# A change to a kernel

A Trainium2 kernel in raw Bass. Each change is traced through the code before it is run; then its result is given, and at the end why.

## The inputs

From the reference program:

~~~python
D_MODEL = 2048
BATCH = 1
SEQ = 256
DEPTH = 1
ATTN_WIDTH = D_MODEL // 2
ATTN_HEAD_DIM = 128
ATTN_HEADS = ATTN_WIDTH // ATTN_HEAD_DIM
DILATED_BRANCHES = ((128, 1), (512, 4), (2048, 16))
ROPE_THETA = 500000.0
ROPE_DIM = ATTN_HEAD_DIM // 4
HG_WIDTH = D_MODEL - ATTN_WIDTH
HG_EXPAND = 128
HG_HEADS = HG_WIDTH // HG_EXPAND
HG_CHUNK = 64
MIX_WIDTH = ATTN_WIDTH + HG_WIDTH
IN_COLS = 3 * ATTN_WIDTH + 4 * HG_WIDTH
D_FF = 4 * D_MODEL
N_MOD = 6
EPS = 1e-6
N_MIXERS = 3
SB_HEADS = 16
SB_HEAD_DIM = D_MODEL // SB_HEADS
SB_WIDTH = SB_HEADS * SB_HEAD_DIM
Q_BLOCK = 128
GM_CHUNK = 128
GM_GROUPS = 16
GM_WIDTH = D_MODEL
GM_GROUP_DIM = GM_WIDTH // GM_GROUPS
SSD_INNER = 2 * D_MODEL
SSD_HEAD_DIM = 64
SSD_HEADS = SSD_INNER // SSD_HEAD_DIM
SSD_GROUPS = 8
SSD_HPG = SSD_HEADS // SSD_GROUPS
SSD_STATE = 128
SSD_CONV = 4
SSD_CHUNK = 128
SSD_CONV_DIM = SSD_INNER + 2 * SSD_GROUPS * SSD_STATE
SSD_PROJ = SSD_INNER + SSD_CONV_DIM + SSD_HEADS
def setup_inputs(seed=0):
    out = dict(first_inputs(seed))
    for name, value in second_inputs(seed + 1).items():
        if name != "x":
            out[name + "_2"] = value
    return out
def setup_inputs(seed=0):
    import zlib
    import numpy as np
    out = dict(_drawn_inputs(seed))
    spreads = {}
    factors = {'norm1_w': 4.108,
     'q_norm_w': 8.0,
     'k_norm_w': 8.0,
     'attn_out_norm_w': 4.353,
     'hg_lb_logits': 6.899,
     'hg_norm_w': 6.569,
     'norm_mix_g_2': 4.396,
     'norm_mlp_g_2': 3.654,
     'sb_q_norm_g_2': 8.0,
     'sb_k_norm_g_2': 8.0}
    for name, (base, spread) in spreads.items():
        noise = np.random.default_rng([zlib.crc32(name.encode()), seed]).standard_normal(out[name].shape)
        drawn = base * np.exp(spread * noise) if base else spread * noise
        out[name] = __import__('jax').numpy.asarray(drawn.astype(out[name].dtype))
    for name, factor in factors.items():
        out[name] = (out[name] * factor).astype(out[name].dtype)
    return out
~~~

## The kernel

This version passes the check below. Parts that the changes do not touch are left out, as marked.

~~~python
from contextlib import ExitStack
import concourse.bass as bass
import numpy as np
from concourse import mybir
F32 = mybir.dt.float32
F32R = mybir.dt.float32r
I32 = mybir.dt.int32
U8 = mybir.dt.uint8
ALU = mybir.AluOpType
ACT = mybir.ActivationFunctionType
AX_X = mybir.AxisListType.X
P = 128
S, D = 256, 2048
T = S // P
KT = D // P
NC_ = 512
CH = 4
HD = 128
GH = NC_ // HD
AW = D // 2
# ... lines 21 to 23 left out
HALF = HD // 8
THETA = 500000.0
NEG = -1e30
SCALE = float(HD) ** -0.5
HG_GROUPS, AT_GROUPS, SB_GROUPS = HW // NC_, AW // NC_, D // NC_
PROJ0 = 0
OUT0 = PROJ0 + 4 * HG_GROUPS + 3 * AT_GROUPS
MLP0 = OUT0 + D // NC_
# ... lines 32 to 38 left out
SHIFT1, SCALE1, GATE1, SHIFT2, SCALE2, GATE2 = range(6)
ADA_BLOCKS = 4 * D // NC_
OUT_EARLY, WO_EARLY = 9, 9
ADA_EARLY = ADA_BLOCKS - D // NC_
ADA_SLOTS = 4 * ADA_EARLY
OUT_ORDER = WO_ORDER = [(b, k) for b in range(3) for k in (0, 1, 2)] + [(b, 3) for b in range(3)] + [(3, k) for k in range(4)]
HG1_SLOT = CH * (OUT0 - 4)
LEVEL_SLOTS = (range(HG1_SLOT, HG1_SLOT + 12),)
def ada_pieces(slot):
    def before(x):
        return 3 * x // 2 if x <= CH * 3 else 3 * CH * 3 // 2 + 2 * (x - CH * 3) - sum(v < x for r in LEVEL_SLOTS for v in r)
    last = 2 * ADA_SLOTS
# ... lines 51 to 57 stand in the diff
PIECES_BEFORE = {0: 0, 1: 4, 2: 6}
MIX_JOBS = 2 + HG_GROUPS + 2 * AT_GROUPS
POWER_OF = {0: 1, 1: 2 + 2 * AT_GROUPS, 2: MIX_JOBS + 1, 3: MIX_JOBS + 2, 5: MIX_JOBS + 3 + 2 * SB_GROUPS}
LEVELS = (1, 2, 4, 8, 16)
WIDTHS = (0, 1, 2, 4, 8, 16, 32, 64, 128)
NFINE = 1 + len(LEVELS)
NLV = len(WIDTHS)
def build(nc, a, out):
    ctx = ExitStack()
    with ctx:
        def sb(name, shape, dt=F32, c=ctx):
            return c.enter_context(nc.sbuf_tensor(name, shape, dt))
        def sem(name):
            return ctx.enter_context(nc.semaphore(name))
        X = sb("X", [P, T, D])
        to_line_a = sb("to_line_a", [P, 96])
        A_hi, A_lo = sb("A_hi", [P, KT, S], F32R), sb("A_lo", [P, KT, S], F32R)
# ... lines 75 to 83 left out
        mod = sb("mod", [P, 6, KT])
        g1, g2, gmix, zero_c, one_c = (sb(n, [P, KT]) for n in ("g1", "g2", "gmix", "zero_c", "one_c"))
# ... lines 86 to 89 left out
        ssq, rstd, mhalf = sb("ssq", [P, 8]), sb("rstd", [P, 8]), sb("mhalf", [P, 8])
        ssq_blocks = sb("ssq_blocks", [P, D // NC_, T])
# ... lines 92 to 100 left out
        QN, KN, VN, GN = (sb(n, [P, T, NC_], c=over) for n in ("QN", "KN", "VN", "GN"))
        qT, bT, kT, E0 = (sb(n, [P, GH, S], c=over) for n in ("qT", "bT", "kT", "E0"))
        AM = sb("AM", [P, 3, GH, P], c=over)
        over.close()
        start = ExitStack()
        MS = sb("MS", [P, 2, D], c=start)
# ... lines 107 to 109 left out
        ACC = sb("ACC", [P, T, D])
        RE, SQ = sb("RE", [P, T, NC_]), sb("SQ", [P, T, NC_])
        gate_w = sb("gate_w", [P, 2, D])
        SEL = sb("SEL", [P, 7 * 32])
        ada_ring = X[:, :, :].rearrange("p t (h n) -> p (t h) n", n=2 * NC_)
# ... lines 115 to 118 left out
        PS = ctx.enter_context(nc.psum_tensor("PS", [P, 8, NC_], F32))
        params_in, bcast_in, x_in = sem("params_in"), sem("bcast_in"), sem("x_in")
        sbw_in, w_rdy = sem("sbw_in"), sem("w_rdy")
        raw_in = [sem(f"raw_in{j}") for j in range(CH)]
        hi_rdy, lo_rdy, chunk_done = sem("hi_rdy"), sem("lo_rdy"), sem("chunk_done")
        pool_const, dve_const, act_const, pe_const = (sem(n) for n in ("pool_const", "dve_const", "act_const", "pe_const"))
        ada_in = [sem(f"ada_in{j}") for j in range(CH)]
        ada_used, ada_sum, arg_rdy = sem("ada_used"), sem("ada_sum"), sem("arg_rdy")
        ring_in = [sem(f"ring_in{j}") for j in range(CH)]
        parts_rdy = sem("parts_rdy")
        gate_w_in, gate_w_used = [sem(f"gate_w_in{i}") for i in range(2)], sem("gate_w_used")
        ring_used, sel_rdy, mod_mm, mod_rdy = (sem(n) for n in ("ring_used", "sel_rdy", "mod_mm", "mod_rdy"))
        sum_rdy, rstd_rdy = sem("sum_rdy"), sem("rstd_rdy")
        y_rdy, x_block, row_rdy = sem("y_rdy"), sem("x_block"), sem("row_rdy")
        g_rdy, a_tr, a_hi, a_lo = sem("g_rdy"), sem("a_tr"), sem("a_hi"), sem("a_lo")
        pair_read = [sem(f"pair_read{i}") for i in range(3)]
        gate_diag, gate_mm, gate_rdy = sem("gate_diag"), sem("gate_mm"), sem("gate_rdy")
        relu_rdy, sq_rdy, h_tr, h_hi, h_lo, acc_read = (sem(n) for n in ("relu_rdy", "sq_rdy", "h_tr", "h_hi", "h_lo", "acc_read"))
        q_sig, f_rdy, g_sig, lv_wide = (sem(n) for n in ("q_sig", "f_rdy", "g_sig", "lv_wide"))
        hg_tr, lv_rdy, lv_mm, lv_cp = (sem(n) for n in ("hg_tr", "lv_rdy", "lv_mm", "lv_cp"))
        o_mm, o_sq, o_out = sem("o_mm"), sem("o_sq"), sem("o_out")
# ... lines 140 to 146 stand in the diff
        def mix_part(j):
            return {"steps": (2 * j, 2 * j + 1), "first": 2 * j, "banks": MIX_BANKS[j]}
        def bank(i, lo=0, hi=NC_):
            return PS[:, i, lo:hi]
        def heads_t(tile, i):
            return tile[:, 2 * i:2 * i + 2, :].rearrange("p h s -> p (h s)")
        def split_hi(act, B, j):
            act.wait_ge(raw_in[j], 16 * (B + 1))
            if not isinstance(B, int) or B >= 1:
                act.wait_ge(chunk_done, 4 * (B - 1) + j + 1)
            act.activation(w_hi[:, j, :, :], raw[:, j, :, :], ACT.Copy).then_inc(hi_rdy, 1)
        def split_lo(dve, B, j):
# ... lines 159 to 165 stand in the diff
                    h, l = hi(k, t), lo(k, t)
                    first, last = start and k == 0, stop and k == CH - 1
# ... lines 168 to 181 stand in the diff
            if turned is not None:
                pe.wait_ge(a_lo, KT // 2 * turned + 2 * (j + 1))
            chunk(pe, B, j, pair, lambda k, t: A_hi[:, CH * j + k, P * t:P * t + P],
                  lambda k, t: A_lo[:, CH * j + k, P * t:P * t + P], j == 0, j == CH - 1)
        def turn_pe(pe, n, src, steps=ALL, first=0, banks=WIDE):
            for pos, i in enumerate(steps):
                if n in PIECES_BEFORE and pos % 2 == 0 and n != 1:
                    pe.wait_ge(y_rdy, PIECES_BEFORE[n] + pos // 2 + 1)
                if pos >= len(banks):
                    pe.wait_ge(a_lo, KT // 2 * n + first + pos - len(banks) + 1)
                for q in range(4):
                    kt, t = 2 * i + q // 2, q % 2
                    mm = pe.transpose(bank(banks[pos % len(banks)], P * q, P * q + P), src[:, t, kt * P:kt * P + P], ident[:, :])
                mm.then_inc(a_tr, 1)
        def block_steps(b):
            return {"steps": (2 * b, 2 * b + 1), "first": 2 * b}
        def normalise(act, src, dst, c):
            for t in range(T):
                cols = slice(NC_ * c, NC_ * c + NC_)
                ins = act.activation(dst[:, t, cols], src[:, t, cols], ACT.Copy, scale=rstd[:, t:t + 1])
            ins.then_inc(y_rdy, 1)
        def columns(i, k):
            return slice(S * k, S * k + S), slice(2 * i + k, 2 * i + k + 1)
        def turn_act(act, n, g, s=None, tmp=None, steps=ALL, first=0, banks=WIDE, norm=None, between=None):
            if norm:
                act.wait_ge(rstd_rdy, POWER_OF[n])
                for c in (0, 1):
                    normalise(act, *norm, c)
            for pos, i in enumerate(steps):
                if norm and pos in (2, 4) and 2 * len(steps) == KT:
                    normalise(act, *norm, pos // 2 + 1)
                act.wait_ge(a_tr, KT // 2 * n + first + pos + 1)
                src, hi = bank(banks[pos % len(banks)]), A_hi[:, 2 * i:2 * i + 2, :].rearrange("p k s -> p (k s)")
                if s is not None and pos >= 2:
                    act.wait_ge(a_lo, KT // 2 * n + first + pos - 1)
                for k in range(2):
                    c, kt = columns(i, k)
                    if s is None:
                        ins = act.activation(hi[:, c], src[:, c], ACT.Copy, scale=g[:, kt])
                    else:
                        act.activation(tmp[:, pos % 2, c], src[:, c], ACT.Identity, bias=s[:, kt], scale=g[:, kt])
                if s is not None:
                    act.drain()
                    ins = act.activation(hi, tmp[:, pos % 2, :], ACT.Copy)
                ins.then_inc(a_hi, 1)
                if between and pos in between:
                    between[pos]()
        def turn_dve(dve, n, g, s=None, tmp=None, steps=ALL, first=0, banks=WIDE, between=None):
            dve.drain()
            for pos, i in enumerate(steps):
                dve.wait_ge(a_hi, KT // 2 * n + first + pos + 1)
                src, hi, lo = (bank(banks[pos % len(banks)]), *(x[:, 2 * i:2 * i + 2, :].rearrange("p k s -> p (k s)")
                                                              for x in (A_hi, A_lo)))
                if s is None:
                    for k in range(2):
                        c, kt = columns(i, k)
                        ins = dve.scalar_tensor_tensor(out=lo[:, c], in0=src[:, c], scalar=g[:, kt], in1=hi[:, c].bitcast(F32),
                                                       op0=ALU.mult, op1=ALU.subtract)
                else:
                    ins = dve.tensor_tensor(lo, tmp[:, pos % 2, :], hi.bitcast(F32), ALU.subtract)
                ins.then_inc(a_lo, 1)
                if between and pos in between:
                    between[pos]()
            dve.drain()
# ... lines 246 to 249 left out
        def rsqrt(dve, w, mul, add, meanwhile=None):
            dve.drain()
            dve.tensor_scalar(ssq[:, 0:w], ssq[:, 0:w], mul, add, ALU.mult, ALU.add).then_inc(sum_rdy, 1)
# ... lines 253 to 258 left out
        def _(sp):
# ... lines 260 to 273 left out
            sp.dma_start(X[:, :, :], a["x"].rearrange("a (t p) d -> p (a t) d", p=P)).then_inc(x_in, 16)
# ... lines 275 to 286 left out
            sp.wait_ge(y_rdy, 4)
# ... lines 288 to 298 left out
            def square(B0, w, order, ada):
                v = w.rearrange("a (j k p) (b n) -> p (a j) k b n", j=CH, p=P, n=NC_)
                for pos, (b, k) in enumerate(order):
# ... lines 302 to 306 left out
                    if ada and pos == 2 * CH - 1:
# ... lines 308 to 311 left out
                        sp.dma_start(X[:, :, :], a["x"].rearrange("a (t p) d -> p (a t) d", p=P)).then_inc(x_in, 16)
            def mlp(M, w1, w2, gates):
# ... lines 314 to 322 left out
                def gate_rows(k, half):
                    if not isinstance(k, int):
                        sp.wait_ge(gate_w_used, k - 1)
                    sp.dma_start(gate_w[:, half, :], ada_g[:, k, GATE2, :]).then_inc(gate_w_in[half], 16)
# ... lines 327 to 356 left out
            for b in range(D // NC_):
                cols = slice(NC_ * b, NC_ * b + NC_)
                sp.wait_ge(acc_read, 4 * 2 * NU + 2 * 2 - 3 + b)
                sp.dma_start(out[:, :, cols].rearrange("a (t p) n -> p (a t) n", p=P), X[:, :, cols]).then_inc(stored, 16)
            sp.wait_ge(stored, 16 * D // NC_)
# ... lines 362 to 373 left out
        def _(pool):
            def const(ins):
                ins.then_inc(pool_const, 1)
# ... lines 377 to 383 left out
            for f in range(HALF):
                ins = pool.memset(invf[:, f:f + 1], float(np.float32(THETA ** (-2.0 * f / (2 * HALF)))))
# ... lines 386 to 397 left out
            def power(i):
                pool.wait_ge(sum_rdy, i + 1)
                pool.tensor_tensor(rstd[:, :], ssq[:, :], mhalf[:, :], ALU.pow).then_inc(rstd_rdy, 1)
# ... lines 401 to 403 left out
            for t in range(T):
                pool.memset(ACC[:, t, :], 0.0).then_inc(acc_read, 1)
            for b in range(D // NC_):
                cols = slice(NC_ * b, NC_ * b + NC_)
# ... lines 408 to 412 left out
                pool.tensor_tensor(X[:, :, cols], X[:, :, cols], ACC[:, :, cols], ALU.add).then_inc(x_block, 1)
# ... lines 414 to 416 left out
        def _(act):
# ... lines 418 to 424 left out
            def hg_own(g, B0, s):
                if s == 4:
                    act.wait_ge(chunk_done, 4 * (B0 + 1))
                    act.activation(KN[:, :, :], PS[:, 0:2, :], ACT.Sigmoid).then_inc(q_sig, 1)
                if s == 8:
                    act.wait_ge(chunk_done, 4 * (B0 + 2))
                    act.wait_ge(pair_read[0], AT_GROUPS + 3 * g + 1)
                    act.activation(KN[:, :, :], PS[:, 2:4, :], ACT.Sigmoid).then_inc(pair_read[1], 1)
                if s == 11:
# ... lines 434 to 440 left out
                    c.then_inc(pair_read[1], 1)
                if s == 12:
                    act.wait_ge(chunk_done, 4 * (B0 + 3))
# ... lines 444 to 447 left out
                    act.activation(VN[:, :, :], PS[:, 0:2, :], ACT.Copy).then_inc(pair_read[0], 1)
                if s == 14:
# ... lines 450 to 454 left out
                    for dst, mul, add, done in ((E0, lb1, lb, f_rdy), (kT, lb1_n, lb1, pair_read[0])):
                        for h in range(GH):
                            hh = GH * g + h
                            ins = act.activation(dst[:, h, :], bank(h // 2, S * (h % 2), S * (h % 2) + S), ACT.Identity,
                                                 bias=add[:, hh:hh + 1], scale=mul[:, hh:hh + 1])
                        ins.then_inc(done, 1)
            def wide_copy(g, l):
# ... lines 462 to 464 left out
                if w == P:
                    ins = act.activation(AM[:, 2, :, :].rearrange("p h s -> p (h s)"), bank(b), ACT.Copy)
                else:
                    for r in range(0, P, 2 * w):
                        ins = act.activation(AM[r:r + w, 0:2, :, r + w:r + 2 * w].rearrange("p r h s -> p (r h) s"),
                                             PS[r:r + w, b:b + 2, :].rearrange("p b (h s) -> p (b h) s", s=P)[:, :, r + w:r + 2 * w],
                                             ACT.Copy)
                ins.then_inc(lv_wide, 1)
            def hg_stage(g, B0, s):
                if s - 1 in range(NFINE, NLV):
                    wide_copy(g, s - 1)
                if s == 0:
                    act.wait_ge(chunk_done, 4 * (B0 + 4))
# ... lines 478 to 483 left out
            def from_pair(dst, p, func, by_row):
                if not by_row:
                    return act.activation(dst[:, :, :], PS[:, 2 * p:2 * p + 2, :], func)
                for t in range(T):
                    ins = act.activation(dst[:, t, :], bank(2 * p + t), func, scale=row_r[:, t:t + 1])
                return ins
            def at_own(n, B0, s, by_row=False):
                if s == 4:
# ... lines 492 to 494 left out
                    act.wait_ge(chunk_done, 4 * (B0 + 1))
                    from_pair(QN, 0, ACT.Square, by_row).then_inc(sq_act, 1)
                if s == 8:
                    act.wait_ge(chunk_done, 4 * (B0 + 2))
                    from_pair(KN, 1, ACT.Square, by_row).then_inc(sq_act, 1)
                if s == 10:
# ... lines 501 to 507 left out
                    c.then_inc(pair_read[0], 1)
                if s == 11:
# ... lines 510 to 512 left out
                    c.then_inc(pair_read[1], 1)
            E0f = E0[:, :, :].rearrange("p h s -> p (h s)")
            AMf = AM[:, :, :, :].rearrange("p r h s -> p (r h s)")
            def at_stage(n, B0, s, stick):
                if s == 0:
                    act.wait_ge(chunk_done, 4 * (B0 + 3))
                    if not isinstance(n, int) or n:
                        act.wait_ge(pv_mm, 4 * n)
                    from_pair(VN, 2, ACT.Copy, stick).then_inc(pair_read[2], 1)
# ... lines 522 to 575 left out
            for pos in range(OUT_EARLY):
# ... lines 577 to 580 left out
                if pos in (2, 4):
                    for b in (pos - 2, pos - 1):
                        gate(b, b, (QN, KN)[b // 2][:, b % 2, :])
            turn_act(act, 1, gmix, **mix_part(3))
            for pos in range(OUT_EARLY, CH * 4):
                split_hi(act, OUT0 + 1 + pos // CH, pos % CH)
            def mlp(m, M):
                def relu(B, U, pair):
                    act.wait_ge(chunk_done, 4 * (B + 1))
                    if not isinstance(U, int) or U:
                        act.wait_ge(sq_rdy, U)
                    if m == 0:
                        act.activation(RE[:, :, :], PS[:, pair:pair + 2, :], ACT.Relu).then_inc(relu_rdy, 1)
                    else:
                        for t in range(T):
                            ins = act.activation(RE[:, t, :], bank(pair + t), ACT.Relu, scale=rstd[:, t:t + 1])
                        ins.then_inc(relu_rdy, 1)
# ... lines 598 to 601 left out
                def turn(U, par):
                    act.wait_ge(h_tr, U + 1)
                    act.activation(H_hi[:, par, :, :].rearrange("p k s -> p (k s)"), PS[:, 6:8, :],
                                   ACT.Copy).then_inc(h_hi, 1)
                def down(B, U, par, end=False):
                    for j in range(CH):
                        if not end:
                            split_hi(act, B + 1, j)
                        if j == 1 and par is not None:
                            turn(U + 1, par)
# ... lines 612 to 616 left out
                for j in range(CH):
                    split_hi(act, M + 2, j)
                    if j == 1:
                        turn(NU * m, 0)
                relu(M + 1, NU * m + 1, 0)
                down(M + 2, NU * m, 1)
                with act.Fori(0, NU // 2 - 1) as i:
                    for e in range(2):
# ... lines 625 to 631 stand in the diff
                if b in (1, 2):
                    split_hi(act, QKV0, b - 1)
            for b in (0, 1):
                turn_act(act, 3, colB[:, RB["nmix"][0]:RB["nmix"][0] + KT], banks=(6, 7) if b else (0, 1), **block_steps(b))
            for b in (2, 3):
                split_hi(act, QKV0, b)
                turn_act(act, 3, colB[:, RB["nmix"][0]:RB["nmix"][0] + KT], banks=(6, 7) if b else (0, 1), **block_steps(b))
            def sb_group(g, first):
# ... lines 640 to 649 left out
            turn_act(act, 4, one_c, steps=LATE4, first=len(EARLY4), banks=NARROW)
            for j in range(CH):
                split_hi(act, WO0 + 3, j)
            for b in range(4):
                split_hi(act, MLP1, b)
                turn_act(act, 5, colB[:, RB["nmlp"][0]:RB["nmlp"][0] + KT], banks=NARROW, **block_steps(b))
            mlp(1, MLP1)
        @block.vector
        def _(dve):
            d = dve.drain
            def root(junk):
                for t in range(T):
                    dve.tensor_tensor_reduce(junk[:, t, :], X[:, t, :], X[:, t, :], 1.0, 0.0, ALU.mult, ALU.add,
                                             ssq[:, t:t + 1])
                rsqrt(dve, T, 1.0 / D, EPS)
            rtf = rt[:, :, :].rearrange("p i n -> p (i n)")
            def block_squares(b, ready=0):
                if ready:
                    dve.wait_ge(x_block, ready)
                for t in range(T):
                    xs = X[:, t, NC_ * b:NC_ * (b + 1)]
                    d()
                    dve.tensor_tensor_reduce(rtf, xs, xs, 1.0, 0.0, ALU.mult, ALU.add, ssq_blocks[:, b, t:t + 1])
            def root_of_blocks():
                d()
                dve.tensor_reduce(ssq[:, 0:T], ssq_blocks[:, :, :].rearrange("p b t -> p t b"), AX_X, ALU.add)
# ... lines 676 to 747 left out
            for h in range(2):
                for k in range(KT):
                    sl = ada_raw[:, k % CH, :]
                    dve.wait_ge(ada_in[k % CH], 16 * (h * (KT // CH) + k // CH + 1))
                    if k == 0:
                        ins = dve.tensor_scalar(MS[:, h, :], sl, sc[:, k:k + 1], None, ALU.mult)
                    else:
                        ins = dve.scalar_tensor_tensor(out=MS[:, h, :], in0=sl, scalar=sc[:, k:k + 1],
                                                       in1=MS[:, h, :], op0=ALU.mult, op1=ALU.add)
                    ins.then_inc(ada_used, 1)
                    dve.wait_ge(ada_used, CH + KT * h + k + 1)
            def modulation(sec0, sec1, b=6):
                n = KT * (sec1 - sec0)
                dve.tensor_tensor(mod[:, sec0:sec1, :].rearrange("p s k -> p (s k)"), bank(b, 0, n),
                                  colA[:, KT * sec0:KT * sec1], ALU.add).then_inc(mod_rdy, 1)
            def scale(g_, sec, nm):
                r0 = RA[nm][0]
                d()
                dve.scalar_tensor_tensor(out=g_[:, :], in0=mod[:, sec, :], scalar=1.0, in1=colA[:, r0:r0 + KT],
                                         op0=ALU.add, op1=ALU.mult).then_inc(g_rdy, 1)
# ... lines 768 to 770 left out
            def ada_collect(n, acc):
# ... lines 772 to 774 left out
                ins = dve.tensor_reduce(ada_part[:, n, :], rtf.rearrange("p (b c) -> p b c", c=32), AX_X, ALU.add)
                if n in (D // NC_ - 1, ADA_EARLY - 1, ADA_BLOCKS - 1):
                    ins.then_inc(parts_rdy, 1)
                d()
            def ada_sums(q):
                k, acc = q % KT, ada_acc[:, q // KT % 2, :, :].rearrange("p c n -> p (c n)")
                dve.wait_ge(ring_in[q % CH], 16 * (q // CH + 1))
                if k == 0:
                    ins = dve.tensor_scalar(acc, ada_ring[:, q % CH, :], sc[:, k:k + 1], None, ALU.mult)
                else:
                    dve.wait_ge(ring_used, q)
                    ins = dve.scalar_tensor_tensor(out=acc, in0=ada_ring[:, q % CH, :], scalar=sc[:, k:k + 1],
                                                   in1=acc, op0=ALU.mult, op1=ALU.add)
                ins.then_inc(ring_used, 1)
            def selector(Z):
# ... lines 790 to 793 left out
                for c in (64, 96):
                    d()
                    ins = dve.tensor_tensor(Z[:, 96:128], Z[:, 96:128], ident[:, c:c + 32], ALU.add)
                ins.then_inc(sel_rdy, 1)
# ... lines 798 to 808 left out
            def hg_own(g, B0, s):
                if s == 5:
                    dve.wait_ge(q_sig, g + 1)
                    dve.scalar_tensor_tensor(out=QN[:, :, :], in0=PS[:, 0:2, :], scalar=SCALE, in1=KN[:, :, :],
                                             op0=ALU.mult, op1=ALU.mult).then_inc(pair_read[0], 1)
                if s == 14:
                    dve.wait_ge(f_rdy, g + 1)
                    dve.wait_ge(pair_read[1], AT_GROUPS + 3 * g + 2)
# ... lines 817 to 822 left out
            def grow(w, g, then):
                half = w // 2
                pair = totals(half, g).rearrange("p (n two) -> p n two", two=2)
# ... lines 826 to 829 left out
                dve.tensor_tensor(k_lo, k_lo, pair[:, :, 1:2].to_broadcast([P, n, half]), ALU.mult).then_inc(then, 1)
                if w < P:
                    dve.tensor_tensor(totals(w, g), pair[:, :, 0], pair[:, :, 1], ALU.mult)
            def hg_stage(g, B0, s):
                if s == 1:
                    dve.wait_ge(g_sig, g + 1)
                    dve.tensor_tensor(GN[:, :, :], PS[:, 2:4, :], GN[:, :, :], ALU.mult).then_inc(pair_read[1], 1)
# ... lines 837 to 854 left out
                if s == 11:
# ... lines 856 to 859 left out
                    if g == 0:
                        dve.wait_ge(y_rdy, PIECES_BEFORE[2])
# ... lines 862 to 866 left out
            def head_norm(n, which, tile, b, scale2, rotate, by_row, meanwhile):
# ... lines 868 to 874 left out
                ins = dve.tensor_tensor(wide(tile[:, :, :]), wide(PS[:, b:b + 2, :]),
                                        rstd[:, 0:8].unsqueeze(2).to_broadcast([P, 8, HD]), ALU.mult)
                if rotate:
# ... lines 878 to 887 left out
                    for t in range(T):
# ... lines 889 to 891 left out
                        ins = dve.tensor_tensor(v[:, :, HALF:2 * HALF], r[2], r[3], ALU.add)
                ins.then_inc(n_rdy, 1)
# ... lines 894 to 904 left out
            def at_stage(n, s, stick, col, between=None):
# ... lines 906 to 915 left out
                if s >= 2 and s % 2 == 0 and s <= 2 * GH:
# ... lines 917 to 929 left out
                    else:
# ... lines 931 to 940 left out
                        for t, (c0, c1_) in enumerate(((0, 128), (128, 384))):
                            pp = E0f[:, 384 + c0:384 + c1_]
                            ins = dve.tensor_tensor_reduce(pp, pp, count[:, c0:c1_], 1.0, 0.0, ALU.mult, ALU.add,
                                                           l_[:, t:t + 1])
                        ins.then_inc(p_rdy, 1)
# ... lines 946 to 963 left out
            for i, (kind, idx, B0, nb) in enumerate(groups):
                for s in range(CH * nb):
# ... lines 966 to 981 left out
                    if kind == "hg" and idx == 0:
# ... lines 983 to 991 left out
                        if s == 14:
                            dve.wait_ge(mod_mm, 1)
                            modulation(GATE1, SHIFT2, 4)
            split_lo(dve, OUT0, CH - 1)
            def tail(n, stick, col, turn, g_, steps, banks, B, splits):
                turn_dve(dve, turn, g_, steps=steps, banks=banks)
# ... lines 998 to 1002 left out
            def gate_block(n, b, sec, dst):
                dve.tensor_tensor(dst.rearrange("p (k c) -> p k c", c=P), ident[:, :].unsqueeze(1).to_broadcast([P, 4, P]),
                                  mod[:, sec, 4 * b:4 * b + 4].unsqueeze(2).to_broadcast([P, 4, P]),
                                  ALU.mult).then_inc(gate_diag, 1)
            def out_block(b):
                dve.wait_ge(gate_rdy, b + 1)
                dve.wait_ge(x_in, 32)
                dve.wait_ge(chunk_done, CH * OUT0 + last_of(OUT_ORDER, b))
                p = b % 3
                dve.tensor_tensor(VN[:, :, :], PS[:, 2 * p:2 * p + 2, :],
                                  (QN, KN)[b // 2][:, b % 2, :].unsqueeze(1).to_broadcast([P, T, NC_]),
                                  ALU.mult).then_inc(pair_read[p], 1)
                d()
                xs = X[:, :, NC_ * b:NC_ * (b + 1)]
                dve.tensor_tensor(xs, xs, VN[:, :, :], ALU.add)
                block_squares(b)
                d()
            for pos in range(OUT_EARLY):
                hg_stage(1, OUT0 - 4, pos + 1)
                if pos:
                    split_lo(dve, OUT0 + 1 + (pos - 1) // CH, (pos - 1) % CH)
# ... lines 1024 to 1028 left out
                ada_slot(CH * OUT0 + pos)
            hg_stage(1, OUT0 - 4, 11)
            turn_dve(dve, 1, gmix, **mix_part(3))
            for b in range(3):
                split_lo(dve, OUT0 + 3, b)
                out_block(b)
            split_lo(dve, OUT0 + 3, 3)
            dve.wait_ge(mod_mm, 2)
            modulation(SHIFT2, GATE2)
# ... lines 1038 to 1044 stand in the diff
                    if not isinstance(U, int) or U:
                        dve.wait_ge(h_tr, U)
                    other = RE[:, :, :] if m else PS[:, pair:pair + 2, :]
                    dve.tensor_tensor(SQ[:, :, :], other, RE[:, :, :], ALU.mult).then_inc(sq_rdy, 1)
                def gate_sum(pair, half):
                    d()
                    dve.wait_ge(gate_w_in[half], 16 * (pair + 1))
                    acc = ada_acc[:, :, :, :].rearrange("p a c n -> p (a c n)")
                    c = sc[:, bass.ds(2 * pair + half, 1)]
                    dve.scalar_tensor_tensor(out=acc, in0=gate_w[:, half, :], scalar=c, in1=acc,
                                             op0=ALU.mult, op1=ALU.add).then_inc(gate_w_used, 1)
                def up(B, U, pair=None):
                    for j in range(CH):
                        split_lo(dve, B + 1, j)
                        if pair is not None and j == 1:
                            gate_sum(pair, 0)
                    square(U, 0)
                def turn(U, par):
                    dve.wait_ge(h_hi, U + 1)
                    flat = "p k s -> p (k s)"
                    dve.tensor_tensor(H_lo[:, par, :, :].rearrange(flat), PS[:, 6:8, :],
                                      H_hi[:, par, :, :].rearrange(flat).bitcast(F32), ALU.subtract).then_inc(h_lo, 1)
                def down(B, U, par, pair=None):
                    for j in range(CH):
# ... lines 1069 to 1071 left out
                        dve.tensor_tensor(ac, ac, PS[:, b:b + 2, :], ALU.add).then_inc(acc_read, 1)
                        if j == 1 and par is not None:
                            turn(U + 1, par)
                        if pair is not None and j == 3:
                            gate_sum(pair, 1)
# ... lines 1077 to 1079 left out
                for j in range(CH):
                    split_lo(dve, M + 2, j)
                    if j == 1:
                        turn(NU * m, 0)
# ... lines 1084 to 1088 left out
                    dve.memset(ada_acc[:, :, :, :].rearrange("p a c n -> p (a c n)"), 0.0)
                    with dve.Fori(0, turns) as i:
                        for e in range(2):
                            up(M + 3 + 4 * i + 2 * e, 2 + 2 * i + e, 2 * i + e)
                            down(M + 4 + 4 * i + 2 * e, 1 + 2 * i + e, e, 2 * i + e)
                    for n in range(ADA_EARLY, ADA_BLOCKS):
                        ada_collect(n, ada_acc[:, (n - ADA_EARLY) // 2, n % 2, :])
                with dve.Fori(turns, NU // 2 - 1) as i:
                    for e in range(2):
# ... lines 1098 to 1104 stand in the diff
                turn_dve(dve, 3, colB[:, RB["nmix"][0]:RB["nmix"][0] + KT],
                         banks=(6, 7) if b else (0, 1), **block_steps(b))
            d()
            dve.wait_ge(mod_mm, 3)
            modulation(GATE2, GATE2 + 1)
            d()
            gate_block(4, 0, GATE2, DG[:, 0, :])
            for b in range(4):
                cols = slice(NC_ * b, NC_ * (b + 1))
# ... lines 1114 to 1118 left out
                dve.wait_ge(chunk_done, 4 * (QKV0 - 1) + b + 1)
                pb = pairs[1 + b % 2]
                dve.tensor_tensor(ACC[:, :, cols], ACC[:, :, cols], PS[:, pb:pb + 2, :], ALU.add).then_inc(acc_read, 1)
# ... lines 1122 to 1132 left out
            dve.tensor_copy(row_r[:, :], rstd[:, 0:T]).then_inc(row_rdy, 1)
# ... lines 1134 to 1152 left out
            def wo_block(b):
                dve.wait_ge(chunk_done, CH * WO0 + last_of(WO_ORDER, b))
                xs, p = X[:, :, NC_ * b:NC_ * (b + 1)], b % 3
                dve.tensor_tensor(xs, xs, PS[:, 2 * p:2 * p + 2, :], ALU.add).then_inc(pair_read[p], 1)
# ... lines 1157 to 1172 left out
            for b in range(4):
                cols, pb = slice(NC_ * b, NC_ * (b + 1)), pairs[1 + b % 2]
                dve.wait_ge(chunk_done, 4 * (END - 1) + b + 1)
                dve.tensor_tensor(X[:, :, cols], X[:, :, cols], PS[:, pb:pb + 2, :], ALU.add).then_inc(acc_read, 1)
        @block.tensor
        def _(pe):
            used = [0, 0, 0]
            def take(p):
                if not isinstance(used[p], int) or used[p]:
                    pe.wait_ge(pair_read[p], used[p])
# ... lines 1183 to 1188 left out
            for h in range(2):
                pe.wait_ge(ada_used, CH + KT * (h + 1))
                for k in range(KT):
                    mm = pe.matmul(bank(6, KT * h + k, KT * h + k + 1), MS[:, h, k * P:k * P + P],
                                   ones[:, 0:1], start=True, stop=True)
                mm.then_inc(ada_sum, 1)
            def mod_columns(n0, n1, Z, b=6):
                pe.wait_ge(sel_rdy, 1)
                for r in range(4):
                    rhs = ada_part[:, n0:n1, :].rearrange("p n (c r) -> p (n c) r", r=4)[:, :, r]
                    mm = pe.matmul(bank(b, 0, 4 * (n1 - n0)), Z[:, 96 - 32 * r:224 - 32 * r], rhs,
                                   start=r == 0, stop=r == 3)
                mm.then_inc(mod_mm, 1)
            def turn_group(src, first_bank):
                for i in range(2):
                    for q in range(4):
                        h, t = 2 * i + q // 2, q % 2
                        mm = pe.transpose(bank(first_bank + i, P * q, P * q + P), src[:, t, HD * h:HD * (h + 1)], ident[:, :])
                return mm
            def hg_own(g, s):
# ... lines 1209 to 1211 left out
                if s == 13:
                    take(0)
                    turn_group(KN, 0).then_inc(hg_tr, 1)
            def hg_stage(g, s):
                if s < NLV:
                    l, b = s, level_bank(s, g)
                    if l == 0:
                        pe.wait_ge(pair_read[0], AT_GROUPS + 3 * g + 3)
                        pe.wait_ge(pair_read[1], AT_GROUPS + 3 * g + 2)
# ... lines 1221 to 1224 left out
                    else:
# ... lines 1226 to 1232 left out
                        else:
                            pe.wait_ge(pair_read[2], AT_GROUPS)
                            pe.wait_ge(mod_rdy, 2)
                    q_ = bT if l else qT
                    for h in range(GH):
                        if WIDTHS[l] == P:
                            mm = pe.matmul(bank(b, P * h, P * h + P), kT[:, h, 0:P], q_[:, h, P:S], start=True, stop=True)
                        else:
                            for t in range(T):
                                cols = slice(P * t, P * t + P)
                                mm = pe.matmul(bank(b + t, P * h, P * h + P), kT[:, h, cols], q_[:, h, cols], start=True, stop=True)
                    mm.then_inc(lv_mm, 1)
                if s == 10:
                    pe.wait_ge(lv_wide, (NLV - NFINE) * (g + 1))
                    pe.wait_ge(pair_read[0], AT_GROUPS + 3 * g + 2)
                    for h in range(GH):
                        cols = slice(HD * h, HD * (h + 1))
                        pe.matmul(bank(6, P * h, P * h + P), AM[:, 0, h, :], VN[:, 0, cols], start=True, stop=True)
                        pe.matmul(bank(7, P * h, P * h + P), AM[:, 2, h, :], VN[:, 0, cols], start=True, stop=False)
                        mm = pe.matmul(bank(7, P * h, P * h + P), AM[:, 1, h, :], VN[:, 1, cols], start=False, stop=True)
                    mm.then_inc(o_mm, 1)
            def at_own(n, s):
# ... lines 1255 to 1257 left out
                if s == 11:
                    pe.wait_ge(n_rdy, 2 * n + 2)
                    turn_group(KN, 2).then_inc(n_tr, 1)
            E0f = E0[:, :, :].rearrange("p h s -> p (h s)")
            AMf = AM[:, :, :, :].rearrange("p r h s -> p (r h s)")
            def at_stage(n, s, stick):
                if s >= 1 and s % 2 == 1 and s <= 2 * GH - 1:
# ... lines 1265 to 1270 left out
                    if stick:
                        pe.matmul(bank(6, 0, S), kT[:, h, 0:P], qT[:, h, :], start=True, stop=True)
                        mm = pe.matmul(bank(6, S, S + P), kT[:, h, P:S], qT[:, h, P:S], start=True, stop=True)
                    else:
                        pe.matmul(bank(6, 0, P), qT[:, h, 0:P], kT[:, h, 0:P], start=True, stop=True)
                        mm = pe.matmul(bank(6, P, 3 * P), qT[:, h, P:S], kT[:, h, :], start=True, stop=True)
                    mm.then_inc(s_mm, 1)
                if s >= 2 and s % 2 == 0 and s <= 2 * GH:
# ... lines 1279 to 1282 left out
                    if stick:
                        L = E0f[:, 384:768]
# ... lines 1285 to 1287 left out
                        mm = pe.matmul(bank(7, S, S + P), below[:, :], L[:, S:S + P], start=True, stop=True)
                    else:
                        for i in range(3):
                            mm = pe.transpose(bank(7, P * i, P * i + P), E0f[:, 384 + P * i:512 + P * i], ident[:, :])
                    mm.then_inc(pT_mm, 1)
                if s >= 3 and s % 2 == 1 and s <= 2 * GH + 1:
                    h = (s - 3) // 2
                    cols = slice(HD * h, HD * (h + 1))
                    if h == 0:
                        pe.wait_ge(pair_read[2], n + 1)
# ... lines 1298 to 1300 left out
                    pe.matmul(bank(7, HD, 2 * HD), AMf[:, 2 * P:3 * P], VN[:, 1, cols], start=False, stop=True).then_inc(pv_mm, 1)
            def turn(n, src, **parts):
                turn_pe(pe, n, src, **parts)
# ... lines 1304 to 1306 left out
            for i, (kind, idx, B0, nb) in enumerate(groups):
                prev_used = list(used)
                for s in range(CH * nb):
# ... lines 1310 to 1313 left out
                    if i:
# ... lines 1315 to 1317 left out
                        else:
                            if s == 1:
                                for p in range(2):
                                    pe.wait_ge(pair_read[p], prev_used[p])
# ... lines 1322 to 1326 left out
                    if kind == "hg" and idx == 1:
                        if s in (12, 13):
                            pe.wait_ge(y_rdy, PIECES_BEFORE[1] + s - 11)
# ... lines 1330 to 1333 left out
                        if s in (12, 13, 14):
                            turn(1, MIX, **mix_part(s - 12))
                        if s == 15:
                            hg_stage(1, 0)
            def tail(n, stick, turned, steps, B, order, early):
                for p in range(2):
                    pe.wait_ge(pair_read[p], used[p])
                at_stage(n, 1, stick)
                pe.wait_ge(pv_out, 4 * n)
                pe.wait_ge(pair_read[2], used[2])
                turn(turned, MIX, steps=steps, banks=TAIL)
                for s in range(2, 12):
                    if s - 2 < early:
                        pe.wait_ge(a_lo, KT // 2 * turned + min(len(steps), 2 * (s - 1)))
                        square_chunk(pe, B, order, s - 2, take)
# ... lines 1349 to 1354 left out
            for pos in range(CH * 4):
                if pos < 3:
                    pe.wait_ge(a_lo, KT // 2 + 2 * (pos + 1))
                if pos == 6:
                    pe.wait_ge(gate_rdy, 4)
                if pos == OUT_EARLY:
                    pe.wait_ge(o_out, 2)
                    turn(1, MIX, **mix_part(3))
                    pe.wait_ge(a_lo, 2 * KT // 2)
# ... lines 1364 to 1370 stand in the diff
                    for b in (pos - 2, pos - 1):
                        gate_spread(b, b, E0f[:, NC_ * (b % 2):NC_ * (b % 2 + 1)])
            def mlp(m, M):
                def up(B, U, turned=None, pair=0, turn_last=False):
                    if turned is None and not turn_last:
                        pe.wait_ge(sq_rdy, U)
                    for j in range(CH):
                        a_chunk(pe, B, j, pair, turned)
                        if turned == 5 and j == 0:
# ... lines 1380 to 1382 left out
                def turn_unit(U):
# ... lines 1384 to 1386 left out
                    turn_group(SQ, 6).then_inc(h_tr, 1)
                def down(B, U, par, turn_next, gates=False):
# ... lines 1389 to 1392 left out
                    for j in range(CH):
                        pe.wait_ge(acc_read, 4 * U + 2 * m + j + 1)
                        chunk(pe, B, j, pairs[1 + j % 2], lambda k, t: H_hi[:, par, k, P * t:P * t + P],
# ... lines 1396 to 1403 left out
                up(M, NU * m, (2, 5)[m], pair=pairs[2])
                up(M + 1, NU * m + 1, turn_last=True)
                down(M + 2, NU * m, 0, True)
                with pe.Fori(0, NU // 2 - 1) as i:
                    for e in range(2):
                        up(M + 3 + 4 * i + 2 * e, NU * m + 2 + 2 * i + e)
                        down(M + 4 + 4 * i + 2 * e, NU * m + 1 + 2 * i + e, 1 - e, True)
                down(M + 2 * NU - 1, NU * m + NU - 1, 1, False, m == 0)
            def mix_turn(b):
                pe.wait_ge(x_block, b + 1)
                if b == 1:
                    pe.wait_ge(gate_rdy, 8)
# ... lines 1416 to 1422 stand in the diff
                used[0], used[1], used[2] = base[0] + g, base[1] + g, base[2] + g
                for s in range(12):
                    if s % CH == 0:
                        take(s // CH)
                    if first and s == 0:
                        pe.wait_ge(a_lo, 3 * KT // 2 + 2)
                    a_chunk(pe, B0 + s // CH, s % CH, pairs[s // CH], 3 if first and s < CH else None)
                    if first and s < 2:
                        mix_turn(s + 2)
                    if not first:
                        if s == 1:
                            for p in range(2):
                                pe.wait_ge(pair_read[p], base[p] + g)
# ... lines 1436 to 1445 left out
            turn(4, MIX, steps=LATE4, first=len(EARLY4), banks=NARROW)
            pe.wait_ge(a_lo, 5 * KT // 2)
            def mlp_turn(b):
                pe.wait_ge(pair_read[b % 3], used[b % 3] - (b == 0))
                if b:
                    pe.wait_ge(a_lo, 5 * KT // 2 + 2 * b)
                turn(5, X, banks=NARROW, **block_steps(b))
            for pos in range(WO_EARLY, CH * 4):
                square_chunk(pe, WO0, WO_ORDER, pos, take)
# ... lines 1455 to 1462 left out
def proj_columns():
    cols = [part * AW + g * NC_ for g in range(AT_GROUPS) for part in range(3)]
    return cols + [3 * AW + part * HW + g * NC_ for g in range(HG_GROUPS) for part in range(4)]
# ... lines 1466 to 1481 left out
~~~

## The check

Each version is built for the chip and then run in the instruction-level simulator with its race detector on. The run must end, and the outputs must be finite and agree with the reference within bounds. A version can fail by a data race, a semaphore race, a deadlock, NaN or inf, wrong values, a read of memory that it has not written, or a refusal by the build. The simulator fills memory that was never written with NaN and refuses most reads of bytes that still belong to an earlier tile. The race detector takes semaphore waits and drains, with what follows from them, as order. Queue order serves between TensorE's matmuls and transposes, except in the row-tile case below; on another engine it does not order a compute instruction's write after an earlier compute instruction's read, whatever the distance. It also counts as data races, when nothing orders them, two engines on one PSUM bank and 32-partition quadrant, reads included; two matmuls from different row tiles of one tiling mode into one bank and quadrant; and two Pool instructions in which different Q7 cores both read or both write the same 16 partitions, the cores being counted from each operand's start partition. A wait on an engine's compute instruction covers its earlier compute instructions. Most reads of SBUF or PSUM bytes last written under another tensor's name are refused, padding included.

## Change 1, to the kernel above

~~~diff
--- before.py
+++ after.py
@@ -51,7 +51,7 @@
     return range(min(before(slot), last), min(before(slot + 1), last))
 def ada_collected(slot):
     return [n for q in ada_pieces(slot) if q % KT == KT - 1 for n in (2 * (q // KT), 2 * (q // KT) + 1)]
-WIDE, NARROW, TAIL = (6, 7, 4, 5, 2, 3), (6, 7), (2, 3, 7, 4, 5)
+WIDE, NARROW, TAIL, NEXT = (6, 7, 4, 5, 2, 3), (6, 7), (2, 3, 7, 4, 5), (6, 7, 2, 3, 0, 1)
 MIX_BANKS = ((4, 5), (6, 7), (4, 5), (6, 7))
 EARLY4, LATE4 = (0, 1, 2, 3, 4, 5), (6, 7)
 ALL = tuple(range(KT // 2))
@@ -140,7 +140,7 @@
         sq_act, n_rdy, n_tr = sem("sq_act"), sem("n_rdy"), sem("n_tr")
         s_mm, s_max, p_exp, p_rdy, pT_mm, pT_rdy, pv_mm, pv_out = (
             sem(n) for n in ("s_mm", "s_max", "p_exp", "p_rdy", "pT_mm", "pT_rdy", "pv_mm", "pv_out"))
-        stored = sem("stored")
+        stored, out_half = sem("stored"), sem("out_half")
         pairs = (0, 2, 4)
         def hg_cols(g):
             return MIX[:, :, AW + NC_ * g:AW + NC_ * (g + 1)]
@@ -159,7 +159,7 @@
             dve.wait_ge(hi_rdy, 4 * B + j + 1)
             dve.tensor_tensor(w_lo[:, j, :, :], raw[:, j, :, :], w_hi[:, j, :, :].bitcast(F32),
                               ALU.subtract).then_inc(lo_rdy, 1)
-        def chunk(pe, B, j, pair, hi, lo, start, stop):
+        def chunk(pe, B, j, pair, hi, lo, start, stop, half=None):
             pe.wait_ge(lo_rdy, 4 * B + j + 1)
             for t in range(T):
                 for k in range(CH):
@@ -168,14 +168,16 @@
                     pe.matmul(bank(pair + t), h, w_hi[:, j, k, :], start=first, stop=False)
                     pe.matmul(bank(pair + t), h, w_lo[:, j, k, :], start=False, stop=False)
                     mm = pe.matmul(bank(pair + t), l, w_hi[:, j, k, :], start=False, stop=last)
+                if half is not None and t == 0:
+                    mm.then_inc(half, 1)
             mm.then_inc(chunk_done, 1)
-        def square_chunk(pe, B0, order, pos, take):
+        def square_chunk(pe, B0, order, pos, take, half=None):
             b, k = order[pos]
             mine = [x for x, (b_, _) in enumerate(order) if b_ == b]
             if pos == mine[0]:
                 take(b % 3)
             chunk(pe, B0 + pos // CH, pos % CH, pairs[b % 3], lambda i, t: A_hi[:, CH * k + i, P * t:P * t + P],
-                  lambda i, t: A_lo[:, CH * k + i, P * t:P * t + P], pos == mine[0], pos == mine[-1])
+                  lambda i, t: A_lo[:, CH * k + i, P * t:P * t + P], pos == mine[0], pos == mine[-1], half)
         def last_of(order, b):
             return max(x for x, (b_, _) in enumerate(order) if b_ == b) + 1
         def a_chunk(pe, B, j, pair, turned=None):
@@ -625,7 +627,7 @@
                         up(M + 3 + 4 * i + 2 * e, NU * m + 2 + 2 * i + e)
                         down(M + 4 + 4 * i + 2 * e, NU * m + 1 + 2 * i + e, e)
             act.wait_ge(g_rdy, 2)
-            turn_act(act, 2, g2, mod[:, SHIFT2, :], SQ, norm=(X, ACC))
+            turn_act(act, 2, g2, mod[:, SHIFT2, :], SQ, banks=NEXT)
             mlp(0, MLP0)
             for b in range(4):
                 gate(4 + b, b, (SQ, RE)[b // 2][:, b % 2, :])
@@ -1038,7 +1040,18 @@
             scale(g2, SCALE2, "norm2")
             for j in range(3):
                 split_lo(dve, MLP0, j)
-            out_block(3)
+            for t in range(T):
+                dve.wait_ge(out_half, 1)
+                if t:
+                    dve.wait_ge(chunk_done, CH * (OUT0 + 4))
+                ins = dve.tensor_tensor(VN[:, t, :], bank(t), KN[:, 1, :], ALU.mult)
+                if t:
+                    ins.then_inc(pair_read[0], 1)
+                xs = X[:, t, NC_ * 3:NC_ * 4]
+                d()
+                dve.tensor_tensor(xs, xs, VN[:, t, :], ALU.add)
+                d()
+                dve.tensor_tensor_reduce(rtf, xs, xs, 1.0, 0.0, ALU.mult, ALU.add, ssq_blocks[:, 3, t:t + 1])
             def mlp(m, M, total):
                 def square(U, pair):
                     dve.wait_ge(relu_rdy, U + 1)
@@ -1098,7 +1111,12 @@
                         up(M + 3 + 4 * i + 2 * e, NU * m + 2 + 2 * i + e)
                         down(M + 4 + 4 * i + 2 * e, NU * m + 1 + 2 * i + e, e)
             root_of_blocks()
-            turn_dve(dve, 2, g2, mod[:, SHIFT2, :], SQ)
+            for c in range(4):
+                for t in range(T):
+                    cols = slice(NC_ * c, NC_ * c + NC_)
+                    ins = dve.tensor_scalar(ACC[:, t, cols], X[:, t, cols], rstd[:, t:t + 1], None, ALU.mult)
+                ins.then_inc(y_rdy, 1)
+            turn_dve(dve, 2, g2, mod[:, SHIFT2, :], SQ, banks=NEXT)
             split_lo(dve, MLP0, 3)
             mlp(0, MLP0, ACC)
             def mix_steps(b):
@@ -1364,7 +1382,7 @@
                 if pos == CH * 3 - 1:
                     pe.wait_ge(parts_rdy, 2)
                     mod_columns(D // NC_, ADA_EARLY, SEL[:, :])
-                square_chunk(pe, OUT0, OUT_ORDER, pos, take)
+                square_chunk(pe, OUT0, OUT_ORDER, pos, take, out_half if pos == CH * 4 - 1 else None)
                 if pos < OUT_EARLY:
                     hg_stage(1, pos + 1 if pos < OUT_EARLY - 1 else 10)
                 if pos in (2, 4):
@@ -1416,7 +1434,7 @@
                 if b > 1:
                     pe.wait_ge(a_lo, 3 * KT // 2 + 2 * b)
                 turn(3, X, banks=(6, 7) if b else (0, 1), **block_steps(b))
-            turn(2, ACC)
+            turn(2, ACC, banks=NEXT)
             mlp(0, MLP0)
             def sb_group(base, g, first):
                 B0, n = QKV0 + 3 * g, AT_GROUPS + g
~~~

### Trace

1. The diff in order:
- Constants: adds bank tuple `NEXT` = (6,7,2,3,0,1).
- Semaphores: adds `out_half`.
- `chunk`/`square_chunk`: optional `half`, incremented on the last matmul of t=0.
- ACT: turn 2 loses `norm=(X, ACC)` and takes banks NEXT.
- DVE: `out_block(3)` is replaced by two halves over banks 0 and 1, VN, KN[:,1,:], X columns 1536:2048, rtf and ssq_blocks[:,3,t].
- DVE: after `root_of_blocks()`, eight `tensor_scalar` write ACC from X and rstd and increment y_rdy four times; `turn_dve` takes NEXT.
- PE: passes `out_half` at pos 15; `turn(2, ACC, banks=NEXT)`.

2. `chunk` with half. The `if` sits after the k loop and inside the t loop, so at t=0 it lands on the k=3 matmul with `stop=last`. At pos 15 the order entry is (3,3), which is mine[-1], so stop is true. Pair is pairs[3%3]=0: t=0 finishes bank 0 and t=1 writes bank 1. The chunk_done increment still sits on the last t=1 matmul. `out_half` reaches 1 exactly once, and both DVE waits ask for 1.

3. Does DVE at t=0 read bank 0 while PE writes it? After `out_half` PE writes bank 1 only. The t=1 read of bank 1 waits chunk_done ≥ 4*(OUT0+4) = 4*OUT0+16, the same number as CH*OUT0 + last_of(…,3) = 4*OUT0+16. The next PE writer of banks 0 and 1 is turn 2 at pos 4, behind y_rdy, taken up in step 7.

4. Waits lost with `out_block(3)`: gate_rdy 4, x_in 32 and the chunk_done wait. The last is back for t=1. `x_in` 32 was met by out_block(0) on the same queue. KN[:,1,:] is gate 3, written by ACT. Is that write ordered before the read? PE executes `if pos == 6: pe.wait_ge(gate_rdy, 4)`, and the out_half increment is at pos 15, later on PE. DVE's wait on `out_half` thus carries gate_rdy 4, and (QN, KN)[3//2][:, 1] is indeed KN[:,1,:].

5. Same-engine hazards in the halves. VN[:,t,:] was last read in out_block(2), after which `block_squares` drains. Writing VN, `d()`, X add, `d()`, reduce: each read-after-write has a drain. The rtf write of t=1 follows the drains after t=0's reduce. VN[:,1,:] does not overlap VN[:,0,:]. Reading ssq_blocks waits on the `d()` that opens `root_of_blocks`. Operands are [P,512] each, one in PSUM, which the Trainium skill's PSUM page permits (at most one PSUM tensor input). pair_read[0] still gains exactly one, at t=1, so PE's `used` counts hold.

6. y_rdy count. PIECES_BEFORE[2]=6, so PE waits 7, 8, 9, 10 at pos 0, 2, 4, 6. DVE increments once per c, on t=1, giving 7..10; columns 512c..512c+511 are kt 4c..4c+3, which are steps 2c and 2c+1. Could another engine's increments 5 and 6 be unordered with DVE's? DVE executes `dve.wait_ge(y_rdy, PIECES_BEFORE[2])` at hg_stage 11 of g=0, long before, so value 6 was already observed. A wait of 7 can only be met by the DVE increment. Later turns 3 to 5 are not in PIECES_BEFORE.

7. Banks of turn 2. Banks 6 and 7: turn 1 part 3 was finished by PE's wait a_lo ≥ 16, and the bank 6 read in `modulation(SHIFT2, GATE2)` is earlier on DVE than y_rdy 7. Banks 2 and 3: DVE's out_block(1), also earlier. Banks 0 and 1: DVE's half reads, also earlier. Pos 6 and 7 reuse banks 6 and 7 and wait a_lo 17 and 18, each following ACT's read through a_hi.

8. What did the old interleaving order? Under WIDE, pos 2 and 3 used banks 4 and 5, and up(M) writes pairs[2]=4. Its first chunk waits only a_lo 18. Formerly y_rdy 10 came from ACT after its reads of pos 0..3; that order is gone with the move to DVE. Does anything now collide? NEXT holds neither 4 nor 5, so up(M) touches banks outside the turn. Their former reader, out_block(2), precedes y_rdy 7. up(M+1) writes banks 0 and 1, read at pos 4 and 5, but up(M)'s chunk j=3 waits a_lo 16+8=24, which covers every ACT read. The H turn on 6,7 and down on 2,3 come later still.

9. ACT side. Its removed rstd_rdy wait also ordered SQ (tmp) against older users of bytes it may share. Now the first tmp write waits a_tr 17, which follows PE's y_rdy 7, which follows DVE's work; PE's own reads are earlier too. g2 and SHIFT2 are covered by `act.wait_ge(g_rdy, 2)`. The tmp reuse wait on a_lo is unchanged.

10. ACC written by DVE. `over.close()` means ACC may lie over QN, KN, VN and GN. DVE's own reads there are drained in step 5 and in `root_of_blocks`. ACT's accesses precede its split_hi for MLP0, whose hi_rdy DVE waited on in `split_lo(dve, MLP0, j)`. PE's precede chunk_done 4*OUT0+16. PE then reads ACC fully rewritten under that name. Pool's memset has its wait in left-out lines; it already had to follow PE's transposes, which now follow DVE's writes.

11. Does DVE see rstd before reading it? The tail of `rsqrt` and the rest of `root_of_blocks` are left out. Other DVE readers, `head_norm` and `dve.tensor_copy(row_r[:, :], rstd[:, 0:T])`, need the same order, but the deciding line is not printed. No printed line shows it missing. `tensor_scalar(…, None, ALU.mult)` has the form used in `ada_sums`.

12. Deadlock. DVE waits out_half; PE pos 15 needs lo_rdy of OUT0+3 chunk 3, issued before. ACT's split_hi(MLP0, 3) waits the last chunk_done, then reaches the turn. DVE produces y_rdy before its first a_hi wait, so PE, ACT and DVE advance in turn. X is overwritten only later by Pool, behind mlp work that DVE also performs.

13. No fault follows from the printed lines. The riskiest new access is DVE's read of KN[:,1,:] without its gate wait, closed by `pe.wait_ge(gate_rdy, 4)` ahead of the out_half increment; next is the lost order of step 8, closed by NEXT avoiding banks 4 and 5. The residual doubt is the unseen rstd_rdy wait, which would give a data race. The forecast is a pass.

Verdict before the run: it passes the check (chance of passing: 85 in 100).

### Result

The version passed the check. It also gave the right result on a Trainium2 chip.

## Why change 1 passed

A near version failed with a data race:

~~~text
PsumBankConflict: PSUM bank conflict (core 0): PE WRITE(PS) and the earlier Activation READ(PS) both use PSUM bank 4, partitions 0-31, and nothing orders them: the earlier instruction is Activation instruction #220 and engine PE is only synchronized with Activation instructions through #218.
Prior Instruction I-1609 : ACT Activation out=[dt.float32@SQ_set+256:[[1024, 128], [1, 256]]] in=[dt.float32@PS_set+2304:[[4096, 128], [1, 256]], dt.float32@mod_set+53:[[96, 128], [1, 1]], dt.float32@g2_set+5:[[16, 128], [1, 1]], 0] func=ActivationFunctionType.Identity 
[cut]
~~~

From that version to this one:

~~~diff
--- before.py
+++ after.py
@@ -52,5 +52,5 @@
 def ada_collected(slot):
     return [n for q in ada_pieces(slot) if q % KT == KT - 1 for n in (2 * (q // KT), 2 * (q // KT) + 1)]
-WIDE, NARROW, TAIL = (6, 7, 4, 5, 2, 3), (6, 7), (2, 3, 7, 4, 5)
+WIDE, NARROW, TAIL, NEXT = (6, 7, 4, 5, 2, 3), (6, 7), (2, 3, 7, 4, 5), (6, 7, 2, 3, 0, 1)
 MIX_BANKS = ((4, 5), (6, 7), (4, 5), (6, 7))
 EARLY4, LATE4 = (0, 1, 2, 3, 4, 5), (6, 7)
@@ -628,5 +628,5 @@
                         down(M + 4 + 4 * i + 2 * e, NU * m + 1 + 2 * i + e, e)
             act.wait_ge(g_rdy, 2)
-            turn_act(act, 2, g2, mod[:, SHIFT2, :], SQ)
+            turn_act(act, 2, g2, mod[:, SHIFT2, :], SQ, banks=NEXT)
             mlp(0, MLP0)
             for b in range(4):
@@ -1117,5 +1117,5 @@
                     ins = dve.tensor_scalar(ACC[:, t, cols], X[:, t, cols], rstd[:, t:t + 1], None, ALU.mult)
                 ins.then_inc(y_rdy, 1)
-            turn_dve(dve, 2, g2, mod[:, SHIFT2, :], SQ)
+            turn_dve(dve, 2, g2, mod[:, SHIFT2, :], SQ, banks=NEXT)
             split_lo(dve, MLP0, 3)
             mlp(0, MLP0, ACC)
@@ -1435,5 +1435,5 @@
                     pe.wait_ge(a_lo, 3 * KT // 2 + 2 * b)
                 turn(3, X, banks=(6, 7) if b else (0, 1), **block_steps(b))
-            turn(2, ACC)
+            turn(2, ACC, banks=NEXT)
             mlp(0, MLP0)
             def sb_group(base, g, first):
~~~

The weak place is turn 2 against the first MLP chunk. In the passing kernel ACT made the last `y_rdy` increment in `normalise` at pos 4, after reading pos 0 to 3. PE's wait for `y_rdy` 10 at pos 6 therefore covered banks 4 and 5.

With the normalising on DVE, that order is gone. PE's last waits on the turn before the chunk's first matmul are `a_lo` 18 at pos 7 and again 16+2=18 in `a_chunk` at j=0. These reach ACT only through pos 1.

The near version kept WIDE, whose pos 2 uses bank 4. Its message names an ACT read at `PS_set+2304` = 4·512+256, with `g2_set+5` and `mod_set+53`: bank 4, kt 5, pos 2. The PE write is likely the first matmul of `up(M)` on `pairs[2]`=4, since the message gives only bank and engine. PE was synchronized through #218, and the read is #220.

NEXT = (6, 7, 2, 3, 0, 1) leaves banks 4 and 5 out of the turn. `up(M+1)` writes banks 0 and 1 only after chunk j=3 of `up(M)` has waited for `a_lo` 24, which covers all eight steps. The deciding rule, two engines on one bank and quadrant need an order, reads included, stands in the message and in the Trainium skill's PSUM page.

The trace in hindsight. The forecast was right. Step 8 decided it: it names the order lost from ACT's `y_rdy`, the chunk that waits only for `a_lo` 18, and NEXT avoiding banks 4 and 5. The near version's message confirms it for bank 4, one of that pair. Step 11, and the Pool memset in step 10, rested on left-out lines; the simulator pass and the right chip result settle that no missing rstd wait or ACC order shows. Step 13 put the KN read ahead of the bank reuse, while the near run broke on the bank reuse.

To carry over. When work that signals a semaphore moves to another engine, list which earlier PSUM reads of the old engine that signal also ordered, and check the next writer of each of those banks against the waits that remain.
